# A change to a kernel

A Trainium2 kernel in Tile. Each change is traced through the code before it is run; then its result is given, and at the end why.

## The inputs

From the reference program:

~~~python
D_MODEL = 2048
BATCH = 1
SEQ = 256
DEPTH = 1
MLSTM_HEADS = 8
MLSTM_QK_DIM = 128
MLSTM_V_DIM = 256
MLSTM_QK_WIDTH = MLSTM_HEADS * MLSTM_QK_DIM
MLSTM_V_WIDTH = MLSTM_HEADS * MLSTM_V_DIM
CHUNK = 64
CONV_WIDTH = D_MODEL
CONV_GROUPS = 16
CONV_K = 3
EPS = 1e-6
SPLIT_WIDTHS = (
    MLSTM_QK_WIDTH, MLSTM_QK_WIDTH,
    MLSTM_V_WIDTH, MLSTM_V_WIDTH, MLSTM_V_WIDTH,
    MLSTM_HEADS, MLSTM_HEADS,
    CONV_WIDTH, CONV_WIDTH, CONV_WIDTH, CONV_WIDTH,
    D_MODEL, D_MODEL,
)
IN_WIDTH = sum(SPLIT_WIDTHS)
kernel_name = "hybrid_mlstm_shortconv_gated_block"
_drawn_inputs = setup_inputs
def setup_inputs(seed: int = 0) -> dict:
    key = jax.random.key(seed)
    ks = jax.random.split(key, 16)
    d = D_MODEL
    nrm = jax.random.normal
    x = nrm(ks[0], (BATCH, SEQ, d), jnp.float32)
    c = nrm(ks[1], (BATCH, d), jnp.float32)
    norm1_w = 1.0 + 0.05 * nrm(ks[2], (DEPTH, d), jnp.float32)
    w_ada = 0.3 * d ** -0.5 * nrm(ks[3], (DEPTH, d, 3 * d), jnp.float32)
    b_ada = 0.02 * nrm(ks[4], (DEPTH, 3 * d), jnp.float32)
    w_in = d ** -0.5 * nrm(ks[5], (DEPTH, d, IN_WIDTH), jnp.float32)
    b_in = 0.02 * nrm(ks[6], (DEPTH, IN_WIDTH), jnp.float32)
    offs = _split_offsets()
    f_off = offs[6]
    b_in = b_in.at[:, f_off:f_off + MLSTM_HEADS].add(jnp.linspace(3.0, 6.0, MLSTM_HEADS, dtype=jnp.float32))
    conv_w = CONV_K ** -0.5 * nrm(ks[7], (DEPTH, CONV_K, CONV_WIDTH), jnp.float32)
    headnorm_w = 1.0 + 0.05 * nrm(ks[8], (DEPTH, MLSTM_V_WIDTH), jnp.float32)
    w_proj_a = MLSTM_V_WIDTH ** -0.5 * nrm(ks[9], (DEPTH, MLSTM_V_WIDTH, d), jnp.float32)
    w_proj_b = CONV_WIDTH ** -0.5 * nrm(ks[10], (DEPTH, CONV_WIDTH, d), jnp.float32)
    w_out = d ** -0.5 * nrm(ks[11], (DEPTH, d, d), jnp.float32)
    normf_w = 1.0 + 0.05 * nrm(ks[12], (d,), jnp.float32)
    return {"x": x, "c": c, "norm1_w": norm1_w, "w_ada": w_ada, "b_ada": b_ada,
            "w_in": w_in, "b_in": b_in, "conv_w": conv_w, "headnorm_w": headnorm_w,
            "w_proj_a": w_proj_a, "w_proj_b": w_proj_b, "w_out": w_out, "normf_w": normf_w}
def setup_inputs(seed=0):
    import zlib
    import numpy as np
    out = dict(_drawn_inputs(seed))
    spreads = {}
    factors = {'norm1_w': 5.51, 'b_ada': 4.959, 'headnorm_w': 200.0}
    for name, (base, spread) in spreads.items():
        noise = np.random.default_rng([zlib.crc32(name.encode()), seed]).standard_normal(out[name].shape)
        drawn = base * np.exp(spread * noise) if base else spread * noise
        out[name] = __import__('jax').numpy.asarray(drawn.astype(out[name].dtype))
    for name, factor in factors.items():
        out[name] = (out[name] * factor).astype(out[name].dtype)
    return out
~~~

## The kernel

This version passes the check below. Parts that the changes do not touch are left out, as marked.

~~~python
from collections import deque
from contextlib import ExitStack
import concourse.bass as bass
import concourse.tile as tile
from concourse import mybir
from concourse._compat import with_exitstack
F32 = mybir.dt.float32
F32R = mybir.dt.float32r
AF = mybir.ActivationFunctionType
ALU = mybir.AluOpType
PSUM = bass.MemoryType.PSUM
S, D, NH, DK, DV = 256, 2048, 8, 128, 256
EPS = 1e-6
VW = DV + 2
OFF = {"qk": 0, "v": 2048, "o": 4096, "z": 6144, "if": 8192, "u": 8208, "B": 10256, "C": 12304,
       "zb": 14352, "gA": 16400, "gB": 18448}
COLS = ["n1", "b_shift", "b_scale", "b_gate", "qk", "gA", "gB", "u", "B", "C", "zb", "cw0", "cw1", "cw2"]
COL = {n: 16 * i for i, n in enumerate(COLS)}
NCOL = 16 * len(COLS) + 1
ROWS = ["c", "v", "o", "z", "hn", "nf"]
SEGMENTS = [("qk", 0, 1), ("v", 0, 1), ("o", 0, 2), ("z", 0, 3), ("gA", 0, 5), ("v", 1, 7), ("o", 2, 9),
            ("qk", 1, 16), ("z", 3, 16), ("o", 9, 16), ("v", 7, 16), ("gA", 5, 16)]
ADA = (2.0, 0.82, 0.45)
FEATURE = ("qk", "gA")
KEEP = 4
WARM = (9, 16)
TAIL = ((0, 512), (1024, 512), (512, 256), (1536, 256), (768, 256), (1792, 256))
def units():
    for grp, k0, k1 in SEGMENTS:
        for k in range(k0, k1):
            for half in range(2):
                yield ("outer", grp, k, half)
    for i in range(2):
        yield ("if", "if", i, 0)
    for j in range(4):
        for i in range(8):
            yield ("inner", "gB", j, i)
    for j in range(4):
        for grp in ("u", "C", "B", "zb"):
            for i in range(8):
                yield ("inner", grp, j, i)
    for j in range(4):
        for grp in ("yA", "yB"):
            for i in range(8):
                yield ("inner", grp, j, i)
    for k in range(16):
        for half in range(2):
            yield ("out", "out", k, half)
UNITS = list(units())
def alt(x):
    return x.rearrange("p (a n) -> p n a", a=2)
def unwoven(x):
    return x.rearrange("p b (n a) -> p b a n", a=2)
def halves(x):
    return x.rearrange("p b (a n) -> p b a n", a=2)
@with_exitstack
def body(ctx: ExitStack, tc: tile.TileContext, wu, wa, xT_d, x_d, cols_d, rows_d, out_d):
    nc = tc.nc
    act, dve, pool, pe, sync = nc.scalar, nc.vector, nc.gpsimd, nc.tensor, nc.sync
    slots = ctx.enter_context(tc.tile_pool(name="slots", bufs=1))
    wp = ctx.enter_context(tc.tile_pool(name="wp", bufs=1))
    ps = ctx.enter_context(tc.tile_pool(name="ps", bufs=2, space=PSUM))
    dram = ctx.enter_context(tc.tile_pool(name="dram", bufs=1, space=bass.MemoryType.DRAM))
    ctx.enter_context(tc.manual_schedule())
    RAW, AB, HL, HD = 6, 4, 3, 2
    def slot(tag, shape, name, dt=F32):
        return slots.tile(shape, dt, name=name, tag=tag)
    def psum(tag, name):
        return ps.tile([128, 2, 512], F32, name=name, tag=tag)
    def bcast_row(name, lo=0, n=D):
        return bass.AP(tensor=rows_d.tensor, offset=rows_d.offset + ROWS.index(name) * D + lo, ap=[[0, 128], [1, n]])
    cols = slot("cols", [128, NCOL], "cols")
    ident = slot("ident", [128, 128], "ident")
    ones = slot("ones", [128, 128], "ones")
    eps_c = slot("eps", [128, 1], "eps_c")
    dummy = slot("dummy", [128, 1], "dummy")
    def col(name, i, n=1):
        return cols[:, COL[name] + i:COL[name] + i + n]
    c_b = slot("cb", [128, D], "c_b")
    xT = slot("s2", [128, 16, S], "xT")
    c_row = slot("s3", [128, D], "c_row")
    dve.memset(ones, 1.0)
    dve.memset(c_row[:, 0:1024], 0.0)
    pool.memset(c_row[:, 1024:2048], 0.0)
    dve.memset(dummy, 1.0)
    dve.memset(eps_c, EPS)
    for i in range(4):
        sync.dma_start(xT[:, 4 * i:4 * i + 4, :], xT_d[:, 4 * i:4 * i + 4, :])
        if i == 0:
            sync.dma_start(c_row[0:1, :], rows_d[ROWS.index("c"):ROWS.index("c") + 1, :])
    sync.dma_start(cols, cols_d)
    pool.affine_select(ident, ones, pattern=[[-1, 128]], compare_op=ALU.is_equal, fill=0.0, base=0,
                       channel_multiplier=1)
    identr = slot("identr", [NH, NH], "identr", F32R)
    NU = len(UNITS)
    pieces = [(part, k, half) for k in range(16) for part in (1, 0) for half in range(2)]
    pieces += [(2, k, half) for k in range(16) for half in range(2)]
    stream = []
    at = [0.0] * 4
    for n in range(4, len(pieces)):
        at.append(ADA[0] if n == 4 else at[-1] + 1.0 / ADA[1 if pieces[n][0] < 2 else 2])
    nxt = 0
    for u in range(NU):
        v = max(u - HD, 0)
        need = 4 * (UNITS[v][2] + 1) if UNITS[v][0] == "outer" else 64
        while nxt < len(pieces) and (at[nxt] <= u or nxt < need):
            stream.append(("a", nxt))
            nxt += 1
        stream.append(("w", u))
    raw, head, rest, ada = {}, {}, {}, {}
    state = {"issued": 0, "done": 0, "w": 0, "a": 0, "now": 0}
    def issue():
        while state["issued"] < len(stream):
            what, n = stream[state["issued"]]
            if what == "w":
                if n >= state["w"] + RAW:
                    return
                raw[n] = wp.tile([128, 1024], F32, name=f"raw{n}", tag="raw", bufs=RAW)
                sync.dma_start(raw[n], wu[n])
            else:
                if n >= state["a"] + AB:
                    return
                ada[n] = wp.tile([128, 1024], F32, name=f"ada{n}", tag="ada", bufs=AB)
                part, k, half = pieces[n]
                sync.dma_start(ada[n], wa[part, k, half])
            state["issued"] += 1
    issue()
    act.activation(dummy, dummy, AF.Silu)
    warm = psum("a", "warm")
    def keep_warm(n):
        for _ in range(n):
            pe.matmul(warm[:, 0, 0:128], lhsT=ones, rhs=ones, start=True, stop=True)
    keep_warm(WARM[0])
    cps = []
    for i in range(2):
        cp = psum("g", f"c{i}")
        cps.append(cp)
        for b in range(2):
            lo = 1024 * i + 512 * b
            pe.matmul(cp[:, b, :], lhsT=ones, rhs=c_row[:, lo:lo + 512], start=True, stop=True)
    ssq = psum("a", "ssq")[:, 0, 0:S]
    sqs = [slot(f"s{4 + i}", [128, 4, S], f"sq{i}") for i in range(4)]
    def square(i):
        act.activation(sqs[i], xT[:, 4 * i:4 * i + 4, :], AF.Square)
    def silu_c(j):
        act.activation(c_b[:, 1024 * j:1024 * j + 1024], cps[j].rearrange("p a n -> p (a n)"), AF.Silu)
    def sum_squares(sq, first, last):
        n = sq.shape[1]
        for b in range(n):
            pe.matmul(ssq, lhsT=ones, rhs=sq[:, b, :], start=first and b == 0, stop=last and b == n - 1)
    square(0)
    square(1)
    silu_c(0)
    dve.tensor_tensor(sqs[0], sqs[0], sqs[1], op=ALU.add)
    dve.tensor_tensor(sqs[0][:, 0:2, :], sqs[0][:, 0:2, :], sqs[0][:, 2:4, :], op=ALU.add)
    sum_squares(sqs[0][:, 0:2, :], True, False)
    square(2)
    sum_squares(sqs[2], False, False)
    square(3)
    sum_squares(sqs[3], False, True)
    silu_c(1)
    act.activation(dummy, ones[:, 0:1], AF.Sqrt)
    rstd_b = wp.tile([128, S], F32, name="rstd_b", tag="drest", bufs=2)
    act.activation(rstd_b, ssq, AF.Sqrt, bias=eps_c, scale=1.0 / D)
    act.activation(identr, ident[0:NH, 0:NH], AF.Copy)
    keep_warm(WARM[1])
    bs1 = slot("bs1", [128, 16], "bs1")
    hH = slot("s0", [128, 16, S], "hH", F32R)
    hL = slot("s1", [128, 16, S], "hL", F32R)
    acc = slot("acc", [128, 3, 16, 2], "acc")
    ab = slot("ab", [128, 2, 16], "ab")
    gate = slot("gate", [128, 16], "gate")
    blocks = deque()
    def make_h(k):
        while blocks and blocks[0][1] <= k:
            k0 = blocks.popleft()[1]
            xk, b = xT[:, k0, :], ab[:, 1, k0:k0 + 1]
            act.activation(hH[:, k0, :], xk, AF.Identity, bias=b)
            dve.scalar_tensor_tensor(hL[:, k0, :], xk, b, hH[:, k0, :].bitcast(F32), op0=ALU.add, op1=ALU.subtract)
    def ada_piece(n):
        part, k, half = pieces[n]
        t = ada.pop(n)
        dve.scalar_tensor_tensor(t, t, 1.0, c_b[:, half * 1024:half * 1024 + 1024], op0=ALU.mult, op1=ALU.mult,
                                 accum_out=acc[:, part, k, half:half + 1])
        if n == 0:
            dve.tensor_scalar(bs1, cols[:, COL["b_scale"]:COL["b_scale"] + 16], 1.0, None, op0=ALU.add)
        if n == 2:
            dve.reciprocal(rstd_b, rstd_b)
        if part == 0 and half == 1:
            a, b = ab[:, 0, k:k + 1], ab[:, 1, k:k + 1]
            dve.scalar_tensor_tensor(a, acc[:, 1, k, 0:1], bs1[:, k:k + 1], acc[:, 1, k, 1:2], op0=ALU.add, op1=ALU.add)
            dve.tensor_tensor(a, a, col("n1", k), op=ALU.mult)
            dve.scalar_tensor_tensor(xT[:, k, :], xT[:, k, :], a, rstd_b, op0=ALU.mult, op1=ALU.mult)
            dve.scalar_tensor_tensor(b, acc[:, 0, k, 0:1], col("b_shift", k), acc[:, 0, k, 1:2], op0=ALU.add, op1=ALU.add)
            blocks.append((state["now"], k))
            if k == 0:
                split_head(0, 0)
                make_h(0)
                split_head(0, 1)
        if n == len(pieces) - 1:
            dve.tensor_tensor(gate, acc[:, 2, :, 0], acc[:, 2, :, 1], op=ALU.add)
            dve.tensor_tensor(gate, gate, cols[:, COL["b_gate"]:COL["b_gate"] + 16], op=ALU.add)
    keepH, keepL = {}, {}
    def split_head(n, half):
        if half == 0:
            head[n] = wp.tile([128, 1024], F32R, name=f"wh{n}", tag="wh", bufs=HL)
        act.activation(head[n][:, 512 * half:512 * half + 512], raw[n][:, 512 * half:512 * half + 512], AF.Copy)
    def split(n):
        kind, grp, k, half = UNITS[n]
        if kind == "out" and k >= 16 - KEEP:
            i = (k - (16 - KEEP)) * 2 + half
            head[n], rest[n] = keepH[i], keepL[i]
        else:
            if n:
                head[n] = wp.tile([128, 1024], F32R, name=f"wh{n}", tag="wh", bufs=HL)
            if kind != "if":
                rest[n] = wp.tile([128, 1024], F32R, name=f"wl{n}", tag="wl", bufs=HL)
        r = raw.pop(n)
        if n:
            act.activation(head[n], r, AF.Copy)
        if kind == "if":
            hv = head[n].rearrange("p (k c) -> p k c", k=8)[:, :, 64:128]
            rv = r.rearrange("p (k c) -> p k c", k=8)[:, :, 64:128]
            dve.tensor_tensor(hv, rv, hv.bitcast(F32), op=ALU.subtract)
            return
        dve.tensor_tensor(rest[n], r, head[n].bitcast(F32), op=ALU.subtract)
    def advance(upto):
        while state["done"] < len(stream):
            what, n = stream[state["done"]]
            if what == "w":
                if n > upto:
                    return
                split(n)
                state["w"] = n + 1
            else:
                ada_piece(n)
                state["a"] = n + 1
            state["done"] += 1
            issue()
    def mm_feature(tiles, w, j, sH, sL, k, first, last):
        wH, wL = w
        nb = 4 * len(tiles)
        def block(x):
            return x[k // 4][:, k % 4, :] if isinstance(x, list) else x[:, k, :]
        passes = ((wH, sH, first, False), (wH, sL, False, False), (wL, sH, False, last))
        for w, h, st, en in passes:
            for b in range(nb):
                o = tiles[b // 4].rearrange("p a (b n) -> p (a b) n", b=2)[:, b % 4, :]
                pe.matmul(o, lhsT=w[:, j + 128 * b:j + 128 * b + 128], rhs=alt(block(h)), start=st and b % 2 == 0,
                          stop=en and b % 2 == 1, skip_group_check=True)
    def stationary(a, k, t):
        return a[:, k, 128 * t:128 * t + 128] if a is hH or a is hL else a[:, k, t:S:2]
    def mm_token(o, w, c0, aH, aL, k, t, first, last, banks=(0, 1)):
        wH, wL = w
        for a, ww, st, en in ((aH, wH, first, False), (aH, wL, False, False), (aL, wH, False, last)):
            for b in banks:
                pe.matmul(o[:, b, :], lhsT=stationary(a, k, t), rhs=alt(ww[:, c0 + 512 * b:c0 + 512 * b + 512]),
                          start=st, stop=en, skip_group_check=True)
    ml = {}
    fillers = deque()
    later = deque()
    def run_fillers(n):
        for _ in range(min(n, len(fillers) + len(later))):
            (fillers or later).popleft()()
    dest = {}
    visits = {}
    def outer_begin(grp):
        if grp not in dest:
            tag = {"qk": "s3", "v": "s4", "o": "s5", "z": "s6", "gA": "s7"}[grp]
            if grp == "v":
                dest[grp] = slot(tag, [128, 2, NH, VW], "v_ext")
                dve.memset(dest[grp][:, :, :, DV:DV + 1], 1.0)
                dve.memset(dest[grp][:, :, :, DV + 1:VW], 0.0)
            elif grp in FEATURE:
                dest[grp] = slot(tag, [128, 16, S], grp)
            else:
                dest[grp] = slot(tag, [128, 2, D], grp)
        visits[grp] = visits.get(grp, 0) + 1
    def outer_evac(grp, half, tiles):
        d = dest[grp]
        for i, p in enumerate(tiles):
            if grp in FEATURE:
# ... lines 283 to 286 left out
                if visits[grp] == 1:
                    act.activation(dd, pv, AF.Copy)
                else:
                    dve.tensor_tensor(dd, pv, dd, op=ALU.add)
            else:
                if grp == "v":
                    dd = d[:, i, 4 * half:4 * half + 4, :DV]
# ... lines 294 to 297 left out
                if visits[grp] == 1:
                    act.activation(dd, pv, AF.Copy)
                else:
                    dve.tensor_tensor(dd, pv, dd, op=ALU.add)
    row_tiles = {}
    def row_load(row):
        def go():
            for half in range(2):
                bc = wp.tile([128, 1024], F32, name=f"{row}_{half}", tag="bc", bufs=2)
                sync.dma_start(bc, bcast_row(row, half * 1024, 1024))
                row_tiles[row, half] = bc
        return go
    def row_op(grp, row, op):
        d = dest[grp]
        def part(half, i):
            def go():
                bc = row_tiles[row, half]
                if grp == "v":
                    dd, bb = d[:, i, 4 * half:4 * half + 4, :DV], bc.rearrange("p (h n) -> p h n", h=4)
                else:
                    dd, bb = d[:, i, half * 1024:half * 1024 + 1024], bc
                dve.tensor_tensor(dd, dd, bb, op=op)
            return go
        return [part(half, i) for half in range(2) for i in range(2)]
    def activate(d, func):
        def part(i):
            return lambda: act.activation(d[:, i], d[:, i], func)
        return [part(i) for i in range(d.shape[1])]
    def idle():
        pass
    def outer_after(grp, last_visit):
        if not last_visit:
            return
        d = dest[grp]
        if grp in FEATURE:
            def biased(b):
                def go():
                    for i in (b, b + 1):
                        act.activation(d[:, i, :], d[:, i, :], AF.Sigmoid if grp == "gA" else AF.Identity, bias=col(grp, i))
                return go
            if grp == "qk":
                fillers.append(row_load("z"))
            (later if grp == "gA" else fillers).extend([biased(b) for b in range(0, 16, 2)])
            return
        parts = row_op(grp, grp, ALU.add)
        if grp == "v":
            vL = {}
            vH = slot("s2", [128, 2, NH, VW], "vH", F32R)
            ml["v"] = vH, vL
            def v_split(t, half):
                hs = slice(4 * half, 4 * half + 4)
                def go():
                    act.activation(vH[:, t, hs, :], d[:, t, hs, :], AF.Copy)
                    vL[t, half] = wp.tile([128, 4, VW], F32R, name=f"vL{t}{half}", tag="ada", bufs=AB)
                    dve.tensor_tensor(vL[t, half], d[:, t, hs, :], vH[:, t, hs, :].bitcast(F32), op=ALU.subtract)
                return go
            splits = [v_split(t, half) for half in range(2) for t in range(2)]
            fillers.extend(parts[:2] + [idle] + parts[2:] + [idle] + splits)
        elif grp == "o":
            for f in parts:
                fillers.extend([f, idle])
            fillers.append(row_load("v"))
            fillers.extend(activate(d.rearrange("p t (a n) -> p (t a) n", a=2), AF.Sigmoid))
        elif grp == "z":
            for f in parts:
                fillers.extend([f, idle])
            fillers.append(row_load("hn"))
            fillers.extend(activate(d.rearrange("p t (a n) -> p (t a) n", a=2), AF.Silu))
            for f in row_op("z", "hn", ALU.mult):
                fillers.extend([f, idle])
            fillers.append(row_load("o"))
    def gates_rows(pif):
        R = slot("cb", [NH, 8, S], "gate_rows")
        ml["R"] = R
        def row(i):
            def go():
                lo = 32 * i
                gh, gl = (unwoven(pif[r:r + NH, 0:1, :S]) for r in (lo, 64 + lo))
                act.activation(halves(R[:, i:i + 1, :]), gh, AF.Identity, bias=cols[lo:lo + NH, NCOL - 1:NCOL])
                act.activation(halves(R[:, 2 + i:3 + i, :]), gl, AF.Copy)
                dve.tensor_tensor(R[:, i, :], R[:, i, :], R[:, 2 + i, :], op=ALU.add)
            return go
        fillers.extendleft([row(0), row(1)])
    def gates_math():
        R = ml["R"]
        r = [R[:, i, :] for i in range(8)]
        def one():
            dve.tensor_scalar(r[2], r[1], -1.0, None, op0=ALU.mult)
            dve.tensor_tensor(r[3], r[1], r[2], op=ALU.max)
            act.activation(r[3], r[3], AF.Exp, scale=-1.0)
        def two():
            dve.tensor_scalar(r[4], r[3], 1.0, None, op0=ALU.add)
            act.activation(r[5], r[4], AF.Ln)
            dve.tensor_scalar(r[6], r[4], -1.0, None, op0=ALU.add)
            dve.tensor_tensor(r[6], r[3], r[6], op=ALU.subtract)
            dve.reciprocal(r[7], r[4])
        def three():
            dve.tensor_tensor(r[6], r[6], r[7], op=ALU.mult)
            dve.tensor_tensor(r[5], r[5], r[6], op=ALU.add)
            dve.scalar_tensor_tensor(r[1], r[1], 0.0, r[5], op0=ALU.min, op1=ALU.subtract)
            dve.memset(r[2], 0.0)
            dve.tensor_tensor_scan(r[3], r[1], r[2], 0.0, op0=ALU.add, op1=ALU.add)
        def four():
            dve.tensor_tensor(r[0], r[0], r[3], op=ALU.subtract)
            dve.tensor_tensor_scan(r[4], r[0], r[0], 0.0, op0=ALU.max, op1=ALU.max)
            dve.tensor_scalar(r[5], r[4], -1.0, None, op0=ALU.mult)
            mr = slot("mrow", [NH, 2, S], "mrow", F32R)
            ml["mr"] = mr[:, 0, :], mr[:, 1, :]
            act.activation(mr[:, 0, :], r[5], AF.Copy)
            dve.tensor_tensor(mr[:, 1, :], r[5], mr[:, 0, :].bitcast(F32), op=ALU.subtract)
            dve.scalar_tensor_tensor(r[6], r[3], -1.0, r[4], op0=ALU.mult, op1=ALU.subtract)
        return [one, two, three, four]
    def gates_cols():
        R = ml["R"]
        pt = psum("a", "gates_t")
        for t in range(2):
            ts = slice(128 * t, 128 * t + 128)
            pe.transpose(pt[:, 0, t * 8:t * 8 + 8], R[:, 0, ts], ident[0:NH, 0:NH])
            pe.transpose(pt[:, 0, 16 + t * 8:24 + t * 8], R[:, 6, ts], ident[0:NH, 0:NH])
        gc = slot("gcols", [128, 2, 2, NH], "gcols")
        ml["a"], ml["enm"] = gc[:, 0], gc[:, 1]
        act.activation(gc[:, 0].rearrange("p t h -> p (t h)"), pt[:, 0, 0:16], AF.Copy)
        act.activation(gc[:, 1].rearrange("p t h -> p (t h)"), pt[:, 0, 16:32], AF.Exp)
        ml["ss"] = slot("ss", [128, 2, NH], "ss")
    def stage_a(h):
        qk = dest["qk"]
        ml["started"] = h + 1
        p = psum("a", f"sc{h}")
        q, k = qk[:, h, :], qk[:, NH + h, :]
        pe.matmul(p[:, 0, 0:256], lhsT=k[:, 0:128], rhs=q, start=True, stop=False, skip_group_check=True)
        pe.matmul(p[:, 0, 256:384], lhsT=k[:, 128:256], rhs=q[:, 128:256], start=False, stop=True, skip_group_check=True)
        pick = identr[:, h:h + 1].to_broadcast([NH, 128])
        pe.matmul(p[:, 1, 0:256], lhsT=pick, rhs=ml["mr"][0], start=True, stop=False)
        pe.matmul(p[:, 1, 0:256], lhsT=pick, rhs=ml["mr"][1], start=False, stop=True)
        ml["p", h] = p
    def stage_b1(h):
        p = ml["p", h]
        d = wp.tile([128, 3, 128], F32, name=f"d{h}", tag="dmat", bufs=2)
        df = d.rearrange("p a n -> p (a n)")
        for lo, hi, t in ((0, 256, 0), (256, 384, 1)):
            dve.tensor_scalar(df[:, lo:hi], p[:, 1, 128 * t:256], ml["a"][:, t, h:h + 1], 0.0, op0=ALU.add, op1=ALU.min)
        act.activation(df, df, AF.Exp)
        pool.affine_select(d[:, 0:3:2, :], d[:, 0:3:2, :], pattern=[[0, 2], [1, 128]], compare_op=ALU.is_ge,
                           fill=0.0, base=0, channel_multiplier=-1)
        ml["d", h] = d
    def stage_b2(h):
        p = ml.pop(("p", h))
        df = ml["d", h].rearrange("p a n -> p (a n)")
        dve.scalar_tensor_tensor(df, p[:, 0, 0:384], DK ** -0.5, df, op0=ALU.mult, op1=ALU.mult)
        dH = wp.tile([128, 3, 128], F32R, name=f"dh{h}", tag="dhead", bufs=2)
        dL = wp.tile([128, 3, 128], F32R, name=f"dl{h}", tag="drest", bufs=2)
        act.activation(dH, ml["d", h], AF.Copy)
        ml["d", h] = dH, dL, ml["d", h]
    def stage_b3(h):
        dH, dL, d = ml["d", h]
        dve.tensor_tensor(dL, d, dH.bitcast(F32), op=ALU.subtract)
        ml["d", h] = dH, dL
    def stage_c(h):
        dH, dL = ml.pop(("d", h))
        vH, vL = ml["v"]
        p = psum("a", f"num{h}")
        for t in range(2):
            terms = []
            for s in range(t + 1):
                vh, vl = vH[:, s, h, :], vL[s, h // 4][:, h % 4, :]
                terms += [(dH[:, t + s, :], vh), (dH[:, t + s, :], vl), (dL[:, t + s, :], vh)]
            for i, (d, v) in enumerate(terms):
                pe.matmul(p[:, t, :VW], lhsT=d, rhs=v, start=(i == 0), stop=(i == len(terms) - 1))
        ml["n", h] = p
    def stage_d(h):
        p = ml.pop(("n", h))
        o = dest["o"]
        dn = wp.tile([128, 2, 1], F32, name=f"dn{h}", tag="dn", bufs=2)
        den = p[:, :, DV:DV + 1]
        dve.scalar_tensor_tensor(dn, den, -1.0, ml["enm"][:, :, h:h + 1], op0=ALU.mult, op1=ALU.max)
        dve.tensor_tensor(dn, den, dn, op=ALU.max)
        dve.reciprocal(dn, dn)
        for t in range(2):
            ov = o[:, t, h * DV:h * DV + DV]
            dve.scalar_tensor_tensor(ov, p[:, t, :DV], dn[:, t, :], ov, op0=ALU.mult, op1=ALU.mult)
    def stage_s(h):
        o = dest["o"]
        junk = wp.tile([128, 2, DV], F32, name=f"sq_{h}", tag="bc", bufs=2)
        for t in range(2):
            act.activation(junk[:, t, :], o[:, t, h * DV:h * DV + DV], AF.Square, accum_out=ml["ss"][:, t, h:h + 1])
    def stage_e():
        ss = ml["ss"]
        act.activation(ss, ss, AF.Sqrt, bias=eps_c, scale=1.0 / DV)
        dve.reciprocal(ss, ss)
    def stage_y(h):
        o, z, ss = dest["o"], dest["z"], ml["ss"]
        for t in range(2):
            c = slice(h * DV, h * DV + DV)
            dve.scalar_tensor_tensor(o[:, t, c], o[:, t, c], ss[:, t, h:h + 1], z[:, t, c], op0=ALU.mult, op1=ALU.mult)
    def stage_t(i):
        o = dest["o"]
        if i == 0:
            ml["haH"] = slot("s3", [128, 16, S], "haH", F32R)
            ml["haL"] = []
        p = psum("a", f"yt{i}")
        pv = p.rearrange("p a (b n) -> p (a b) n", b=2)
        for b in range(4):
            for t in range(2):
                kb = 4 * i + b
                pe.transpose(pv[:, b, 128 * t:128 * t + 128], o[:, t, 128 * kb:128 * kb + 128], ident)
        hh, ll = ml["haH"][:, 4 * i:4 * i + 4, :], wp.tile([128, 4, S], F32R, name=f"haL{i}", tag="ada", bufs=AB)
        ml["haL"].append(ll)
        act.activation(hh, pv, AF.Copy)
        dve.tensor_tensor(ll, pv, hh.bitcast(F32), op=ALU.subtract)
        if i == 3:
            ml["x"] = slot("s5", [128, 2, D], "x_res")
            sync.dma_start(ml["x"], x_d.rearrange("(t p) d -> p t d", p=128))
    def queue_mlstm():
        def heads(*calls):
            live = [(f, h) for f, h in calls if 0 <= h < NH]
            def go():
                for f, h in live:
                    f(h)
            return go
        fillers.extend(gates_math())
        fillers.extend([idle, idle, gates_cols])
        for i in range(NH + 3):
            fillers.append(heads((stage_s, i - 4), (stage_b1, i - 1)))
            fillers.append(heads((stage_b2, i - 1), (stage_d, i - 3), (stage_b3, i - 1)))
            fillers.append(heads((stage_c, i - 2), (stage_a, i)))
        fillers.append(lambda: (stage_s(NH - 1), stage_e()))
        def y2(i):
            return lambda: (stage_y(i), stage_y(i + 1))
        def yt(i):
            return lambda: stage_t(i)
        fillers.extend([y2(0), y2(2), yt(0), y2(4), yt(1), y2(6), yt(2), idle, yt(3)])
    hb = {}
    def operands(grp):
        if grp == "yA":
            return ml["haH"], ml["haL"]
        if grp == "yB":
            return hb["H"], hb["L"]
        return hH, hL
    def inner_evac(grp, j, p):
        pv = p.rearrange("p a (b n) -> p (a b) n", b=2)
        blocks = [4 * j + b for b in range(4)]
        js = slice(4 * j, 4 * j + 4)
        if grp == "gB":
            if j == 0:
                hb["g"] = slot("s4", [128, 16, S], "gB")
            g = hb["g"][:, js, :]
            for b in range(4):
                act.activation(g[:, b, :], pv[:, b, :], AF.Identity, bias=col("gB", blocks[b]))
        elif grp == "u":
            if j == 0:
                hb["cv"] = slot("cb", [128, 2, 4, S], "conv_tmp")
            u = hb["cv"][:, 0]
            for b in range(4):
                act.activation(u[:, b, :], pv[:, b, :], AF.Identity, bias=col("u", blocks[b]))
        elif grp == "C":
            cu = wp.tile([128, 4, S + 4], F32, name=f"cu{j}", tag="bc", bufs=2)
            u, y = hb["cv"][:, 0], hb["cv"][:, 1]
            pool.memset(cu[:, :, 0:4:2], 0.0)
            for b in range(4):
                dve.scalar_tensor_tensor(cu[:, b, 4:], pv[:, b, :], col("C", blocks[b]), u[:, b, :],
                                         op0=ALU.add, op1=ALU.mult)
            dve.tensor_copy(cu[:, :, 1:4:2], cu[:, :, S:S + 4:2])
            def conv(b):
                def go():
                    dve.tensor_scalar(y[:, b, :], cu[:, b, 0:S], col("cw0", blocks[b]), None, op0=ALU.mult)
                    dve.scalar_tensor_tensor(y[:, b, :], cu[:, b, 2:S + 2], col("cw1", blocks[b]), y[:, b, :],
                                             op0=ALU.mult, op1=ALU.add)
                    dve.scalar_tensor_tensor(y[:, b, :], cu[:, b, 4:S + 4], col("cw2", blocks[b]), y[:, b, :],
                                             op0=ALU.mult, op1=ALU.add)
                return go
# ... lines 568 to 580 left out
            def one():
                dve.tensor_tensor(y, y, sz, op=ALU.mult)
            def two():
                h, l = halves(hb["H"][:, js, :]), halves(hb["L"][:, js, :])
                act.activation(h, unwoven(y), AF.Copy)
                dve.tensor_tensor(l, unwoven(y), h.bitcast(F32), op=ALU.subtract)
# ... lines 587 to 597 left out
            def merge():
                dve.tensor_tensor(g, g, a, op=ALU.add)
            def merge_split():
                act.activation(hb["mH"][:, js, :], g, AF.Copy)
                dve.tensor_tensor(hb["mL"][:, js, :], g, hb["mH"][:, js, :].bitcast(F32), op=ALU.subtract)
            fillers.extend([merge, merge_split])
    fin = {}
    def out_prepare():
        for i, tag in enumerate(("s2", "s6")):
            t = slot(tag, [128, 4, 1024], f"keepH{i}", F32R)
            for b in range(4):
                keepH[4 * i + b] = t[:, b, :]
        for i, tag in enumerate(("s3", "s4")):
            t = slot(tag, [128, 4, 1024], f"keepL{i}", F32R)
            for b in range(4):
                keepL[4 * i + b] = t[:, b, :]
    def gate_broadcast():
        row = dram.tile([16, 128], F32, name="gate_row")
        sync.dma_start(row.rearrange("k p -> p k"), gate)
        fin["gate_b"] = slot("cb", [128, D], "gate_b")
        sync.dma_start(fin["gate_b"], bass.AP(tensor=row.tensor, offset=row.offset, ap=[[0, 128], [1, D]]))
    def norm_weights():
        for i in range(2):
            fin["nf", i] = wp.tile([128, 1024], F32, name=f"nf{i}", tag="ada", bufs=AB)
            sync.dma_start(fin["nf", i], bcast_row("nf", 1024 * i, 1024))
# ... lines 623 to 628 left out
        cs = slice(lo, lo + n)
# ... lines 630 to 637 left out
        act.activation(x, r, AF.Square, accum_out=ss)
        if not t or lo < 1536:
            pool.tensor_tensor(r, r, norm_row(lo, n), op=ALU.mult)
    def norm_row(lo, n):
        return fin["nf", lo // 1024][:, lo % 1024:lo % 1024 + n]
    def out_partial(step):
        ss, sl = fin["ss"][:, 1, :], fin["ssl"]
        if step == 0:
            dve.tensor_scalar(ss[:, 1:2], ss[:, 0:1], ss[:, 2:3], sl[:, 0:1], op0=ALU.add, op1=ALU.add)
        else:
            dve.tensor_scalar(ss[:, 1:2], ss[:, 1:2], sl[:, 1:2], sl[:, 2:3], op0=ALU.add, op1=ALU.add)
            dve.tensor_scalar(ss[:, 3:4], ss[:, 1:2], 1.0 / D, EPS, op0=ALU.mult, op1=ALU.add)
    def out_root(t):
        tot = fin["tot"][:, t, :]
        if t == 0:
            dve.tensor_reduce(tot, fin["ss"][:, t, :], axis=mybir.AxisListType.X, op=ALU.add)
            act.activation(tot, tot, AF.Sqrt, bias=eps_c, scale=1.0 / D)
        else:
            act.activation(tot, fin["ssl"][:, 3:4], AF.Sqrt, bias=fin["ss"][:, t, 3:4], scale=1.0 / D)
# ... lines 657 to 674 left out
    for n, (kind, grp, k, half) in enumerate(UNITS):
# ... lines 676 to 739 left out
        else:
# ... lines 741 to 746 left out
            if kept:
                if k == 15:
                    for b in range(2):
                        out_evac(0, 1024 * half + 512 * b, 512, cur[0, half][:, b, :])
            else:
                mm_token(cur[1, half], w, 0, hb["mH"], hb["mL"], k, 1, k == 0, False)
                head.pop(n)
                rest.pop(n)
            run_fillers(len(fillers) if kept else 1)
    for lo, n in TAIL:
        half, c0 = divmod(lo, 1024)
        b, at_b = divmod(c0, 512)
        p = cur[1, half][:, b, at_b:at_b + n]
        for k in range(16 - KEEP, 16):
            u = NU - 2 * (16 - k) + half
            for a, w in ((hb["mH"], head[u]), (hb["mH"], rest[u]), (hb["mL"], head[u])):
                wb = alt(w[:, 512 * b:512 * b + 512])[:, at_b // 2:(at_b + n) // 2, :]
                pe.matmul(p, lhsT=stationary(a, k, 1), rhs=wb, start=False,
                          stop=k == 15 and w is head[u] and a is hb["mL"], skip_group_check=True)
        out_evac(1, lo, n, p)
        if (lo, n) == TAIL[0]:
            out_root(0)
        elif (lo, n) in TAIL[2:4]:
            out_finish(0, (0, 1) if (lo, n) == TAIL[2] else (2, 3))
        if (lo, n) in (TAIL[3], TAIL[5]):
            out_partial(TAIL.index((lo, n)) - 3)
    out_root(1)
    out_finish(1, (0, 2, 1, 3))
def kernel(**inputs):
    import numpy as np
    import concourse.bacc as _bacc
    import concourse.tile as _tile
    from concourse.bass_utils import run_bass_kernel_spmd as _run
    a = {k: np.asarray(v) for k, v in inputs.items()}
    w_in, wpa, wpb, w_out = a["w_in"][0], a["w_proj_a"][0], a["w_proj_b"][0], a["w_out"][0]
    b_in = a["b_in"][0]
    w_if = np.zeros((D, 128), w_in.dtype)
    for lo in (0, 64):
        w_if[:, lo:lo + NH] = w_in[:, OFF["if"]:OFF["if"] + NH]
        w_if[:, lo + 32:lo + 32 + NH] = w_in[:, OFF["if"] + NH:OFF["if"] + 2 * NH]
    def evens_odds(blk):
        return blk.reshape(128, 2, 256, 2).transpose(0, 1, 3, 2).reshape(128, 1024)
    def unit(kind, grp, k, half):
        if kind == "outer":
            c = OFF[grp] + 1024 * half
            blk = w_in[128 * k:128 * k + 128, c:c + 1024]
            return blk if grp in FEATURE else evens_odds(blk)
        if kind == "out":
            return evens_odds(w_out[128 * k:128 * k + 128, 1024 * half:1024 * half + 1024])
        if kind == "if":
            return w_if[1024 * k:1024 * k + 1024].reshape(8, 128, 128).transpose(1, 0, 2).reshape(128, 1024)
        src, c = {"yA": (wpa, 0), "yB": (wpb, 0)}.get(grp, (w_in, OFF.get(grp)))
        blk = src[256 * half:256 * half + 256, c + 512 * k:c + 512 * k + 512]
        return blk.reshape(2, 128, 512).transpose(1, 0, 2).reshape(128, 1024)
    wu = np.stack([unit(*u) for u in UNITS])
    wa = np.ascontiguousarray(a["w_ada"][0].T).reshape(3, 16, 128, 2, 1024).transpose(0, 1, 3, 2, 4)
    x = a["x"][0]
    xT = np.ascontiguousarray(x.T).reshape(16, 128, S).transpose(1, 0, 2)
    def c16(v):
        return v.reshape(-1, 128).T
    b_ada = a["b_ada"][0]
    parts = {"n1": a["norm1_w"][0], "b_shift": b_ada[0:D], "b_scale": b_ada[D:2 * D], "b_gate": b_ada[2 * D:],
             "cw0": a["conv_w"][0, 0], "cw1": a["conv_w"][0, 1], "cw2": a["conv_w"][0, 2]}
    bif = np.zeros((128, 1), b_in.dtype)
    bif[0:NH, 0] = b_in[OFF["if"]:OFF["if"] + NH]
    bif[32:32 + NH, 0] = b_in[OFF["if"] + NH:OFF["if"] + 2 * NH]
    cols = np.concatenate([c16(parts[n] if n in parts else b_in[OFF[n]:OFF[n] + D]) for n in COLS] + [bif], axis=1)
    rows = np.stack([a["c"][0], b_in[OFF["v"]:OFF["v"] + D], b_in[OFF["o"]:OFF["o"] + D],
                     b_in[OFF["z"]:OFF["z"] + D], a["headnorm_w"][0], a["normf_w"]])
    arrays = {"wu": wu, "wa": wa, "xT": xT, "x": x, "cols": cols, "rows": rows}
    arrays = {k: np.ascontiguousarray(v) for k, v in arrays.items()}
    nc = _bacc.Bacc("TRN2", target_bir_lowering=False, num_devices=1, dynamic_dma_scratch_size=1024)
    aps = [nc.dram_tensor(k, v.shape, mybir.dt.from_np(v.dtype), kind="ExternalInput").ap() for k, v in arrays.items()]
    aps.append(nc.dram_tensor("out", (S, D), F32, kind="ExternalOutput").ap())
    with _tile.TileContext(nc) as tc:
        body(tc, *aps)
    r = _run(nc, [arrays], core_ids=[0])
    return r.results[0]["out"].reshape(1, S, D)
~~~

## The check

Each version is built for the chip and then run in the instruction-level simulator with its race detector on. The run must end, and the outputs must be finite and agree with the reference within bounds. A version can fail by a data race, a semaphore race, a deadlock, NaN or inf, wrong values, a read of memory that it has not written, or a refusal by the build. The simulator fills memory that was never written with NaN and refuses most reads of bytes that still belong to an earlier tile. Tile gives a tile its slot at its first write; tiles of one tag take their slots in the order in which the code first writes them, while other ready work may be reordered; a deadlock over slots is found when the kernel is built.

## Change 1, to the kernel above

~~~diff
--- before.py
+++ after.py
@@ -20,10 +20,11 @@
 ROWS = ["c", "v", "o", "z", "hn", "nf"]
 SEGMENTS = [("qk", 0, 1), ("v", 0, 1), ("o", 0, 2), ("z", 0, 3), ("gA", 0, 5), ("v", 1, 7), ("o", 2, 9),
             ("qk", 1, 16), ("z", 3, 16), ("o", 9, 16), ("v", 7, 16), ("gA", 5, 16)]
-ADA = (2.0, 0.82, 0.45)
+ADA = (2.0, 0.41)
+GATE = [*range(77, 98, 2), 108, 111, 122, 125, 128]
 FEATURE = ("qk", "gA")
 KEEP = 4
-WARM = (9, 16)
+WARM = (9, 5, 8, 12)
 TAIL = ((0, 512), (1024, 512), (512, 256), (1536, 256), (768, 256), (1792, 256))
 def units():
     for grp, k0, k1 in SEGMENTS:
@@ -62,7 +63,7 @@
     ps = ctx.enter_context(tc.tile_pool(name="ps", bufs=2, space=PSUM))
     dram = ctx.enter_context(tc.tile_pool(name="dram", bufs=1, space=bass.MemoryType.DRAM))
     ctx.enter_context(tc.manual_schedule())
-    RAW, AB, HL, HD = 6, 4, 3, 2
+    RAW, AB, HL, HD = 6, 2, 3, 2
     def slot(tag, shape, name, dt=F32):
         return slots.tile(shape, dt, name=name, tag=tag)
     def psum(tag, name):
@@ -86,43 +87,48 @@
     dve.memset(eps_c, EPS)
     for i in range(4):
         sync.dma_start(xT[:, 4 * i:4 * i + 4, :], xT_d[:, 4 * i:4 * i + 4, :])
-        if i == 0:
-            sync.dma_start(c_row[0:1, :], rows_d[ROWS.index("c"):ROWS.index("c") + 1, :])
+    act.dma_start(c_row[0:1, :], rows_d[ROWS.index("c"):ROWS.index("c") + 1, :])
     sync.dma_start(cols, cols_d)
     pool.affine_select(ident, ones, pattern=[[-1, 128]], compare_op=ALU.is_equal, fill=0.0, base=0,
                        channel_multiplier=1)
     identr = slot("identr", [NH, NH], "identr", F32R)
     NU = len(UNITS)
-    pieces = [(part, k, half) for k in range(16) for part in (1, 0) for half in range(2)]
-    pieces += [(2, k, half) for k in range(16) for half in range(2)]
+    items = [(part, 0, half) for part in (1, 0) for half in range(2)]
+    items += [(part, k, None) for k in range(1, 16) for part in (1, 0)]
+    NA = len(items)
+    items += [(2, k, None) for k in range(16)]
+    at = [0.0] * 4 + [ADA[0] + n / ADA[1] for n in range(30)] + GATE
     stream = []
-    at = [0.0] * 4
-    for n in range(4, len(pieces)):
-        at.append(ADA[0] if n == 4 else at[-1] + 1.0 / ADA[1 if pieces[n][0] < 2 else 2])
     nxt = 0
     for u in range(NU):
         v = max(u - HD, 0)
-        need = 4 * (UNITS[v][2] + 1) if UNITS[v][0] == "outer" else 64
-        while nxt < len(pieces) and (at[nxt] <= u or nxt < need):
+        need = 4 + 2 * UNITS[v][2] if UNITS[v][0] == "outer" else NA
+        while nxt < len(items) and (at[nxt] <= u or nxt < need):
             stream.append(("a", nxt))
             nxt += 1
         stream.append(("w", u))
     raw, head, rest, ada = {}, {}, {}, {}
-    state = {"issued": 0, "done": 0, "w": 0, "a": 0, "now": 0}
+    state = {"issued": 0, "done": 0, "taken": [0, 0], "freed": [0, 0], "now": 0}
+    def ring(what, n):
+        return (0, True) if what != "a" else (1, items[n][2] != 0)
     def issue():
         while state["issued"] < len(stream):
             what, n = stream[state["issued"]]
+            q, last = ring(what, n)
+            if state["taken"][q] >= state["freed"][q] + (RAW, AB)[q]:
+                return
             if what == "w":
-                if n >= state["w"] + RAW:
-                    return
                 raw[n] = wp.tile([128, 1024], F32, name=f"raw{n}", tag="raw", bufs=RAW)
                 sync.dma_start(raw[n], wu[n])
             else:
-                if n >= state["a"] + AB:
-                    return
-                ada[n] = wp.tile([128, 1024], F32, name=f"ada{n}", tag="ada", bufs=AB)
-                part, k, half = pieces[n]
-                sync.dma_start(ada[n], wa[part, k, half])
+                part, k, half = items[n]
+                if half != 1:
+                    ada[n] = wp.tile([128, D], F32, name=f"ada{n}", tag="ada", bufs=AB)
+                else:
+                    ada[n] = ada[n - 1]
+                cs = slice(0, D) if half is None else slice(1024 * half, 1024 * half + 1024)
+                sync.dma_start(ada[n][:, cs], wa[part, k, :, cs])
+            state["taken"][q] += last
             state["issued"] += 1
     issue()
     act.activation(dummy, dummy, AF.Silu)
@@ -138,32 +144,46 @@
         for b in range(2):
             lo = 1024 * i + 512 * b
             pe.matmul(cp[:, b, :], lhsT=ones, rhs=c_row[:, lo:lo + 512], start=True, stop=True)
-    ssq = psum("a", "ssq")[:, 0, 0:S]
+    ssq = psum("a", "ssq")
     sqs = [slot(f"s{4 + i}", [128, 4, S], f"sq{i}") for i in range(4)]
     def square(i):
         act.activation(sqs[i], xT[:, 4 * i:4 * i + 4, :], AF.Square)
     def silu_c(j):
         act.activation(c_b[:, 1024 * j:1024 * j + 1024], cps[j].rearrange("p a n -> p (a n)"), AF.Silu)
-    def sum_squares(sq, first, last):
-        n = sq.shape[1]
-        for b in range(n):
-            pe.matmul(ssq, lhsT=ones, rhs=sq[:, b, :], start=first and b == 0, stop=last and b == n - 1)
+    def fold(i):
+        sq = sqs[i][:, 0:2, :]
+        dve.tensor_tensor(sq, sq, sqs[i][:, 2:4, :], op=ALU.add)
+        for b in range(2):
+            for t in range(2):
+                pe.matmul(ssq[:, t, 0:128], lhsT=sq[:, b, 128 * t:128 * t + 128], rhs=ones,
+                          start=i == 0 and b == 0, stop=i == 3 and b == 1)
     square(0)
     square(1)
     silu_c(0)
+    keep_warm(WARM[1])
     dve.tensor_tensor(sqs[0], sqs[0], sqs[1], op=ALU.add)
-    dve.tensor_tensor(sqs[0][:, 0:2, :], sqs[0][:, 0:2, :], sqs[0][:, 2:4, :], op=ALU.add)
-    sum_squares(sqs[0][:, 0:2, :], True, False)
+    fold(0)
     square(2)
-    sum_squares(sqs[2], False, False)
+    fold(2)
     square(3)
-    sum_squares(sqs[3], False, True)
+    fold(3)
     silu_c(1)
     act.activation(dummy, ones[:, 0:1], AF.Sqrt)
+    rs = slot("rs", [128, 2, 1], "rs")
+    act.activation(rs, ssq[:, :, 0:1], AF.Sqrt, bias=eps_c, scale=1.0 / D)
+    act.activation(identr, ident[0:NH, 0:NH], AF.Copy)
+    keep_warm(WARM[2])
     rstd_b = wp.tile([128, S], F32, name="rstd_b", tag="drest", bufs=2)
-    act.activation(rstd_b, ssq, AF.Sqrt, bias=eps_c, scale=1.0 / D)
-    act.activation(identr, ident[0:NH, 0:NH], AF.Copy)
-    keep_warm(WARM[1])
+    rb = psum("g", "rb")
+    def x_norm():
+        dve.reciprocal(rs, rs)
+        for t in range(2):
+            dg = wp.tile([128, 128], F32, name=f"dg{t}", tag="dmat", bufs=2)
+            act.activation(dg, ident, AF.Copy, scale=rs[:, t, :])
+            pe.matmul(rb[:, 0, 128 * t:128 * t + 128], lhsT=ones, rhs=dg, start=(t == 0), stop=(t == 1),
+                      skip_group_check=True)
+        keep_warm(WARM[3])
+        act.activation(rstd_b, rb[:, 0, 0:S], AF.Copy)
     bs1 = slot("bs1", [128, 16], "bs1")
     hH = slot("s0", [128, 16, S], "hH", F32R)
     hL = slot("s1", [128, 16, S], "hL", F32R)
@@ -178,28 +198,34 @@
             act.activation(hH[:, k0, :], xk, AF.Identity, bias=b)
             dve.scalar_tensor_tensor(hL[:, k0, :], xk, b, hH[:, k0, :].bitcast(F32), op0=ALU.add, op1=ALU.subtract)
     def ada_piece(n):
-        part, k, half = pieces[n]
-        t = ada.pop(n)
-        dve.scalar_tensor_tensor(t, t, 1.0, c_b[:, half * 1024:half * 1024 + 1024], op0=ALU.mult, op1=ALU.mult,
-                                 accum_out=acc[:, part, k, half:half + 1])
+        part, k, half = items[n]
+        t, cb = ada.pop(n), c_b
+        if half is not None:
+            cs = slice(1024 * half, 1024 * half + 1024)
+            t, cb = t[:, cs], c_b[:, cs]
+        i = half or 0
+        dve.scalar_tensor_tensor(t, t, 1.0, cb, op0=ALU.mult, op1=ALU.mult, accum_out=acc[:, part, k, i:i + 1])
+        a, b = ab[:, 0, k:k + 1], ab[:, 1, k:k + 1]
+        xk = xT[:, k, :]
         if n == 0:
             dve.tensor_scalar(bs1, cols[:, COL["b_scale"]:COL["b_scale"] + 16], 1.0, None, op0=ALU.add)
-        if n == 2:
-            dve.reciprocal(rstd_b, rstd_b)
-        if part == 0 and half == 1:
-            a, b = ab[:, 0, k:k + 1], ab[:, 1, k:k + 1]
-            dve.scalar_tensor_tensor(a, acc[:, 1, k, 0:1], bs1[:, k:k + 1], acc[:, 1, k, 1:2], op0=ALU.add, op1=ALU.add)
-            dve.tensor_tensor(a, a, col("n1", k), op=ALU.mult)
-            dve.scalar_tensor_tensor(xT[:, k, :], xT[:, k, :], a, rstd_b, op0=ALU.mult, op1=ALU.mult)
-            dve.scalar_tensor_tensor(b, acc[:, 0, k, 0:1], col("b_shift", k), acc[:, 0, k, 1:2], op0=ALU.add, op1=ALU.add)
+        elif n == 1:
+            x_norm()
+            dve.tensor_tensor(acc[:, 1, 0, 0:1], acc[:, 1, 0, 0:1], acc[:, 1, 0, 1:2], op=ALU.add)
+        elif n == 3:
+            dve.tensor_tensor(acc[:, 0, 0, 0:1], acc[:, 0, 0, 0:1], acc[:, 0, 0, 1:2], op=ALU.add)
+        if n == 2 or part == 1 and k > 0:
+            dve.tensor_scalar(a, acc[:, 1, k, 0:1], bs1[:, k:k + 1], col("n1", k), op0=ALU.add, op1=ALU.mult)
+            dve.scalar_tensor_tensor(xk, xk, a, rstd_b if k else rb[:, 0, 0:S], op0=ALU.mult, op1=ALU.mult)
+        if n == 3 or part == 0 and k > 0:
+            dve.tensor_tensor(b, acc[:, 0, k, 0:1], col("b_shift", k), op=ALU.add)
             blocks.append((state["now"], k))
             if k == 0:
                 split_head(0, 0)
                 make_h(0)
                 split_head(0, 1)
-        if n == len(pieces) - 1:
-            dve.tensor_tensor(gate, acc[:, 2, :, 0], acc[:, 2, :, 1], op=ALU.add)
-            dve.tensor_tensor(gate, gate, cols[:, COL["b_gate"]:COL["b_gate"] + 16], op=ALU.add)
+        if n == len(items) - 1:
+            dve.tensor_tensor(gate, acc[:, 2, :, 0], cols[:, COL["b_gate"]:COL["b_gate"] + 16], op=ALU.add)
     keepH, keepL = {}, {}
     def split_head(n, half):
         if half == 0:
@@ -231,10 +257,10 @@
                 if n > upto:
                     return
                 split(n)
-                state["w"] = n + 1
             else:
                 ada_piece(n)
-                state["a"] = n + 1
+            q, last = ring(what, n)
+            state["freed"][q] += last
             state["done"] += 1
             issue()
     def mm_feature(tiles, w, j, sH, sL, k, first, last):
@@ -348,7 +374,9 @@
                 hs = slice(4 * half, 4 * half + 4)
                 def go():
                     act.activation(vH[:, t, hs, :], d[:, t, hs, :], AF.Copy)
-                    vL[t, half] = wp.tile([128, 4, VW], F32R, name=f"vL{t}{half}", tag="ada", bufs=AB)
+                    if t == 0:
+                        both = wp.tile([128, 2, 4, VW], F32R, name=f"vL{half}", tag="ada", bufs=AB)
+                        vL[0, half], vL[1, half] = both[:, 0], both[:, 1]
                     dve.tensor_tensor(vL[t, half], d[:, t, hs, :], vH[:, t, hs, :].bitcast(F32), op=ALU.subtract)
                 return go
             splits = [v_split(t, half) for half in range(2) for t in range(2)]
@@ -500,8 +528,10 @@
             for t in range(2):
                 kb = 4 * i + b
                 pe.transpose(pv[:, b, 128 * t:128 * t + 128], o[:, t, 128 * kb:128 * kb + 128], ident)
-        hh, ll = ml["haH"][:, 4 * i:4 * i + 4, :], wp.tile([128, 4, S], F32R, name=f"haL{i}", tag="ada", bufs=AB)
-        ml["haL"].append(ll)
+        if i % 2 == 0:
+            both = wp.tile([128, 8, S], F32R, name=f"haL{i}", tag="ada", bufs=AB)
+            ml["haL"] += [both[:, 0:4, :], both[:, 4:8, :]]
+        hh, ll = ml["haH"][:, 4 * i:4 * i + 4, :], ml["haL"][i]
         act.activation(hh, pv, AF.Copy)
         dve.tensor_tensor(ll, pv, hh.bitcast(F32), op=ALU.subtract)
         if i == 3:
@@ -799,7 +829,7 @@
         blk = src[256 * half:256 * half + 256, c + 512 * k:c + 512 * k + 512]
         return blk.reshape(2, 128, 512).transpose(1, 0, 2).reshape(128, 1024)
     wu = np.stack([unit(*u) for u in UNITS])
-    wa = np.ascontiguousarray(a["w_ada"][0].T).reshape(3, 16, 128, 2, 1024).transpose(0, 1, 3, 2, 4)
+    wa = np.ascontiguousarray(a["w_ada"][0].T).reshape(3, 16, 128, D)
     x = a["x"][0]
     xT = np.ascontiguousarray(x.T).reshape(16, 128, S).transpose(1, 0, 2)
     def c16(v):
~~~

### Trace

1. The diff, hunk by hunk.
- Constants: `ADA` gets two entries, `GATE` is new, `WARM` has four entries.
- `AB` goes from 4 to 2 (tag "ada").
- Prologue: the `c_row` DMA moves to the ACT queue; `pieces` becomes `items`; `ring`, `taken` and `freed` replace the counters; "ada" tiles become `[128, D]`.
- Norm: `ssq` uses two PSUM banks with tokens on partitions; new `rs` (slots), `dg` (tag "dmat"), `rb` (PSUM tag "g"); `rstd_b` is written later.
- `ada_piece`: full-row reductions into column 0 of `acc`, and new arithmetic for `a`, `b` and `gate`.
- `advance`: frees through `ring`.
- `v_split` and `stage_t`: pairs merged into one "ada" tile each.
- Host: `wa` has shape (3, 16, 128, 2048).

2. Are the lists of equal length? `items` has 4, then 15 × 2 = 30, so `NA` = 34, then 16 more: 50. `GATE` has 11 from `range(77, 98, 2)` and 5 more, 16; `at` has 4 + 30 + 16 = 50. `need = 4 + 2 * k` is 4 for k=0, 6 for k=1 and 34 for k=15, which is every shift and scale item through block k. The old `4 * (k + 1)` covered the same blocks.

3. Can the ring starve itself? First trip: item 0 (half 0) opens a tile and `taken[1]` stays 0; item 1 reuses `ada[0]` and makes it 1; items 2 and 3 make it 2. w0 and w1 follow, since `at[4]` = 2.0 places item 4 just before w2, and item 4 stops on 2 >= 0 + 2. `ada_piece(0)` frees nothing and `ada_piece(1)` makes `freed[1]` 1, after which item 4 is traced. In the middle each item takes one and frees one. If `issued` equals `done`, `taken` equals `freed` in both rings, so the next entry can always issue. `split_head(0, 0)` at n=3 finds `raw[0]`, because w0 was issued in the first call. Each `ada.pop(n)` has its own key, since n=1 stores the shared tile under 1.

4. Is the half-row sharing safe? Item 0 touches columns 0:1024, item 1 columns 1024:2048, and each in-place product stays inside its own columns. `wa[part, k, :, cs]` matches the host shape, and row p is output feature 128k+p over d, as the product with `c_b` needs.

5. Does the ACT-queue DMA overtake the memsets of `c_row`? DVE writes the first half and Pool the second. Tile orders the DMA after both writers and the matmuls after the DMA. The Trainium skill's DMA page lists ACT as an HWDGE issuer, so a plain load there is legal.

6. Sum of squares. `sqs[0]` first absorbs `sqs[1]`, then `fold(0)` leaves two blocks holding eight; `fold(2)` and `fold(3)` leave two holding four each. All 16 blocks are counted once. The output `ssq[:, t, 0:128]` has partition = token and every column equal. Do the starts clear a neighbour's partial sum? t=0 and t=1 lie in different 512-float banks, and the PSUM page gives the zero region as one bank by the written quadrants. `start=i == 0 and b == 0` happens once per bank, stop once at i=3, b=1. Other PE work that lands between, if any, goes to other banks.

7. `rs` reads column 0 of both banks, written by the folds, and is `[128, 2, 1]`. `x_norm` takes the reciprocal in place, then `dg` is `ident` scaled by a `[128, 1]` pointer. The Trainium skill's ScalarE page allows a per-partition pointer as scale; no pointer bias goes with this Copy. `ones` times `dg` gives each partition the value of token j in column j. With start only at t=0, the bits of columns 128:256 are clear and the second matmul overwrites. All of `rb[:, 0, 0:256]` is written before it is read.

8. Slots of the new tiles. "g" is first written as c0, c1, rb: `rb` waits for `silu_c(0)` on c0's slot, and its readers are the `rstd_b` copy and the n=2 product, all before unit 0's split. "a" holds `warm` and `ssq`; `keep_warm(WARM[3])` reuses `warm`, and no third "a" tile is written before. "dmat" holds dg0 and dg1 long before `d0`. `rstd_b` still precedes every `dL`.

9. Does the read of `rb` by ACT and DVE collide? Both touch one bank. Tile serializes same-bank pairs of two engines within a tensor, so the DVE product follows the ACT copy. The product has a single PSUM tensor input, `rb`; `xk` is in SBUF, so the one-PSUM-input rule is kept.

10. Arithmetic of `a` and `b`. For k=0 the two halves are summed at n=1 and n=3 into column 0; `a` is written at n=2, `b` at n=3. For k=1..15 one full-row item fills column 0, and column 1 is never read. `a = (acc + bs1) * n1` and `b = acc + b_shift` equal the old forms. `bs1` is written at n=0, before n=2; `rstd_b` before the first k>0. `gate` reads `acc[:, 2, :, 0]` after item 49, by when all 16 columns are written.

11. Tag "ada" afterwards. Could `vL0` wait on an undone item? v ends after 138 units by the segment counts (2, 4, 8, 14, 24, 36, 50, 80, 106, 120, 138, 160); the last gate item stands before w128 in the stream, so it is consumed earlier. `vL` has two tiles for two slots; the splits run t=0 before t=1 in each half, so `vL[1, half]` exists when written. `haL0` needs vL0's release; the last `stage_c` precedes `stage_t(0)` in the fillers. `haL` gains two views at i=0 and two at i=2, so `ml["haL"][i]` is present at each i, and it stays a list for `block(x)`.

12. The later users: `norm_weights` takes two "ada" tiles. Formerly haL0 and haL1 had to be released first; now haL0 and haL2, the second of which holds blocks 8..15 and is read until the last yA unit, j=3, i=7. The call site is left out. A call before that unit would stall the sync queue; a call in the output phase would not. The printed lines show no such early call.

13. Space. "ada" was 4 × 4128 = 16512 bytes; now 2 × (2·4·258·4 = 8256) = 16512. The only new slot is `rs`, 8 bytes of data, 32 if padded. The large parts: s0..s7 131328, cb 8192, raw 24576, ada 16512, wh and wl 24576, bc 8320, drest, dmat and dhead 9216; sum 222720. Small visible slots and `dn` add about 4990, for about 227710, against 229376 less the 1024 of scratch the kernel asks for, 228352. The left-out `fin` tiles come on top, so the exact total cannot be formed, but growth is only 32 bytes.

14. Remaining references: the visible lines no longer use `pieces`, `state["w"]` or `state["a"]`. The unit loop is partly left out and is untouched by the diff.

15. Weighing: no certain fault was found. The riskiest new access is the n=2 read of `rb` in PSUM, closed by the `start=(t == 0)` pair and Tile's bank ordering; the residual doubts are the slot wait of `nf1` behind `haL2` and the narrow SBUF margin. The forecast is a pass.

Verdict before the run: it passes the check (chance of passing: 83 in 100).

### Result

The version passed the check.

## Why change 1 passed

A near version deadlocked:

~~~text
DeadlockException: Deadlock detected!
Tile gate_rows_4251 (needed by I-4252, InstActivation from kernel.py::409) is waiting for a slot of tag 'cb' of pool 'slots' (bufs=1); all of that tag's slots are held by c_b_73.
Tile raw169_4259 (needed by I-4260, InstDMACopy from kernel.py::122) is waiting for a slot of tag 'raw' of pool 'wp' (bufs=6); all of that tag's slots are held by ada34_4208, raw164_4084, raw165_4114, raw166_4143, raw167_4174, raw168_4233.
If the tiles on a line above must be live at the same time, raise bufs= for their tag or give some of them another tag.
  line 856, in kernel: with _tile.TileContext(nc) as tc:
~~~

From that version to this one:

~~~diff
--- before.py
+++ after.py
@@ -22,5 +22,5 @@
             ("qk", 1, 16), ("z", 3, 16), ("o", 9, 16), ("v", 7, 16), ("gA", 5, 16)]
 ADA = (2.0, 0.41)
-GATE = (168.0, 0.2)
+GATE = [*range(77, 98, 2), 108, 111, 122, 125, 128]
 FEATURE = ("qk", "gA")
 KEEP = 4
@@ -97,6 +97,6 @@
     items += [(part, k, None) for k in range(1, 16) for part in (1, 0)]
     NA = len(items)
-    items += [(2, k, half) for k in range(16) for half in range(2)]
-    at = [0.0] * 4 + [ADA[0] + n / ADA[1] for n in range(30)] + [GATE[0] + n / GATE[1] for n in range(32)]
+    items += [(2, k, None) for k in range(16)]
+    at = [0.0] * 4 + [ADA[0] + n / ADA[1] for n in range(30)] + GATE
     stream = []
     nxt = 0
@@ -105,5 +105,5 @@
         need = 4 + 2 * UNITS[v][2] if UNITS[v][0] == "outer" else NA
         while nxt < len(items) and (at[nxt] <= u or nxt < need):
-            stream.append(("a" if nxt < NA else "r", nxt))
+            stream.append(("a", nxt))
             nxt += 1
         stream.append(("w", u))
@@ -121,8 +121,4 @@
                 raw[n] = wp.tile([128, 1024], F32, name=f"raw{n}", tag="raw", bufs=RAW)
                 sync.dma_start(raw[n], wu[n])
-            elif what == "r":
-                part, k, half = items[n]
-                ada[n] = wp.tile([128, 1024], F32, name=f"ada{n}", tag="raw", bufs=RAW)
-                sync.dma_start(ada[n], wa[part, k, :, 1024 * half:1024 * half + 1024])
             else:
                 part, k, half = items[n]
@@ -207,5 +203,5 @@
         if half is not None:
             cs = slice(1024 * half, 1024 * half + 1024)
-            t, cb = t[:, cs] if n < NA else t, c_b[:, cs]
+            t, cb = t[:, cs], c_b[:, cs]
         i = half or 0
         dve.scalar_tensor_tensor(t, t, 1.0, cb, op0=ALU.mult, op1=ALU.mult, accum_out=acc[:, part, k, i:i + 1])
@@ -230,6 +226,5 @@
                 split_head(0, 1)
         if n == len(items) - 1:
-            dve.tensor_tensor(gate, acc[:, 2, :, 0], acc[:, 2, :, 1], op=ALU.add)
-            dve.tensor_tensor(gate, gate, cols[:, COL["b_gate"]:COL["b_gate"] + 16], op=ALU.add)
+            dve.tensor_tensor(gate, acc[:, 2, :, 0], cols[:, COL["b_gate"]:COL["b_gate"] + 16], op=ALU.add)
     keepH, keepL = {}, {}
     def split_head(n, half):
~~~

The delicate point is `c_b`. It sits in the one-slot tag "cb", is read by every `ada_piece` product, and is next replaced by `gate_rows` in `gates_rows`, after the two "if" units, 160 and 161.

`GATE = [*range(77, 98, 2), 108, 111, 122, 125, 128]` keeps this right: the last item is streamed before w128, so the last read of `c_b` precedes the first write of `gate_rows`.

The near version had `GATE = (168.0, 0.2)`, with 32 half items at 168, 173, ... 323. `ada34` is the first of them. The message names both ends: `gate_rows_4251`, written by an ACT activation, waits for `c_b_73`, while `raw169_4259` waits for a "raw" ring holding `ada34` and raw164 to raw168. `c_b` cannot be released before products whose weights load behind raw169. Likely raw164 to raw168 stay held because their ACT splits queue behind I-4252, in the written order that `tc.manual_schedule()` keeps.

The deciding rule, from the code and the message: with `bufs=1`, every reader of the old tile must be able to finish before the next tile's first write. Moving the gate items to the "ada" ring alone, with the late times kept, was not run.

On a chip. No chip run of this version is shown, and a pass in the simulator leaves that open.

The trace in hindsight. The forecast was right. Step 11 came nearest: it places the last gate item before w128 and counts the outer units up to 160, both correct, but uses them only for the "ada" tag. Step 10 notes that `gate` waits for item 49. Neither joins these to `c_b` and `gate_rows` sharing tag "cb", the place where the near version broke, so that risk was left unexamined.



Step 12 rested on the left-out call of `norm_weights`, step 13 on the left-out `fin` tiles, and step 8's "no third "a" tile" on the partly left-out unit loop. The pass settles the slot wait of `nf1` and the SBUF margin.

To carry over. When a change moves the last readers of a tile in a one-slot tag, in a kernel that runs under `tc.manual_schedule()` as this one does, check that all of them come, in the traced order, before the first write of the next tile under that tag; here every `ada_piece` that reads `c_b` must come before `gate_rows`.
